# A change to a kernel

A Trainium2 kernel in raw Bass. Each change is traced through the code before it is run; then its result is given, and at the end why.

## The inputs

From the reference program:

~~~python
D_MODEL = 1024
BATCH = 1
SEQ = 256
DEPTH = 2
N_META = 16
Q_BLOCK = 128
ROPE_THETA = 500000.0
RMS_EPS = 1e-6
MLA_HEADS = 8
MLA_NOPE = 64
MLA_ROPE = 32
MLA_V = 64
MLA_Q_RANK = 384
MLA_KV_RANK = 256
DIFF_HEADS = 4
DIFF_DH = 64
DIFF_ROPE = DIFF_DH // 4
D_FF = -(-(8 * D_MODEL) // (3 * 256)) * 256
COL_Q_LAT = MLA_Q_RANK
COL_KV_LAT = MLA_KV_RANK
COL_K_ROPE = MLA_ROPE
COL_DIFF_Q = DIFF_HEADS * 2 * DIFF_DH
COL_DIFF_K = DIFF_HEADS * 2 * DIFF_DH
COL_DIFF_V = DIFF_HEADS * 2 * DIFF_DH
COL_GATE_A = D_MODEL
COL_GATE_B = D_MODEL
IN_COLS = COL_Q_LAT + COL_KV_LAT + COL_K_ROPE + COL_DIFF_Q + COL_DIFF_K + COL_DIFF_V + COL_GATE_A + COL_GATE_B
kernel_name = "hybrid_mla_diffattn_gated_block"
_drawn_inputs = setup_inputs
def setup_inputs(seed: int = 0) -> dict:
    key = jax.random.key(seed)
    ks = jax.random.split(key, 20)
    f32 = jnp.float32
    def w(k, shape, fan_in):
        return jax.random.normal(k, shape, f32) * (fan_in ** -0.5)
    def gain(k, shape):
        return 1.0 + 0.02 * jax.random.normal(k, shape, f32)
    return {
        "x": jax.random.normal(ks[0], (BATCH, SEQ, D_MODEL), f32),
        "meta_tokens": jax.random.normal(ks[1], (N_META, D_MODEL), f32),
        "norm_mix_pre": gain(ks[2], (DEPTH, D_MODEL)),
        "norm_mix_post": gain(ks[3], (DEPTH, D_MODEL)),
        "norm_ffn_pre": gain(ks[4], (DEPTH, D_MODEL)),
        "norm_ffn_post": gain(ks[5], (DEPTH, D_MODEL)),
        "w_in": w(ks[6], (DEPTH, D_MODEL, IN_COLS), D_MODEL),
        "mla_q_norm": gain(ks[7], (DEPTH, MLA_Q_RANK)),
        "mla_kv_norm": gain(ks[8], (DEPTH, MLA_KV_RANK)),
        "mla_w_uq": w(ks[9], (DEPTH, MLA_Q_RANK, MLA_HEADS * (MLA_NOPE + MLA_ROPE)), MLA_Q_RANK),
        "mla_w_ukv": w(ks[10], (DEPTH, MLA_KV_RANK, MLA_HEADS * (MLA_NOPE + MLA_V)), MLA_KV_RANK),
        "w_o_mla": w(ks[11], (DEPTH, MLA_HEADS * MLA_V, D_MODEL), MLA_HEADS * MLA_V),
        "diff_lambda": 0.1 * jax.random.normal(ks[12], (DEPTH, 4, DIFF_DH), f32),
        "diff_subln": gain(ks[13], (DEPTH, 2 * DIFF_DH)),
        "w_o_diff": w(ks[14], (DEPTH, DIFF_HEADS * 2 * DIFF_DH, D_MODEL), DIFF_HEADS * 2 * DIFF_DH),
        "w_out": w(ks[15], (DEPTH, D_MODEL, D_MODEL), D_MODEL),
        "w_gate_up": w(ks[16], (DEPTH, D_MODEL, 2 * D_FF), D_MODEL),
        "w_down": w(ks[17], (DEPTH, D_FF, D_MODEL), D_FF),
    }
def setup_inputs(seed=0):
    import zlib
    import numpy as np
    out = dict(_drawn_inputs(seed))
    spreads = {}
    factors = {'norm_ffn_post': 3.379,
     'mla_q_norm': 8.0,
     'mla_kv_norm': 7.302,
     'diff_lambda': 8.0,
     'diff_subln': 7.788}
    for name, (base, spread) in spreads.items():
        noise = np.random.default_rng([zlib.crc32(name.encode()), seed]).standard_normal(out[name].shape)
        drawn = base * np.exp(spread * noise) if base else spread * noise
        out[name] = __import__('jax').numpy.asarray(drawn.astype(out[name].dtype))
    for name, factor in factors.items():
        out[name] = (out[name] * factor).astype(out[name].dtype)
    return out
~~~

## The kernel

This version passes the check below. Parts that the changes do not touch are left out, as marked.

~~~python
import concourse.bass as bass
from concourse import mybir
from contextlib import ExitStack
import math
import numpy as np
P = 128
D_MODEL, SEQ, DEPTH, N_META = 1024, 256, 2, 16
TOK = SEQ + N_META
MLA_HEADS, NOPE, ROPE, MLA_V = 8, 64, 32, 64
Q_RANK, KV_RANK = 384, 256
DIFF_HEADS, DIFF_DH = 4, 64
DIFF_ROPE = DIFF_DH // 4
D_FF = -(-(8 * D_MODEL) // (3 * 256)) * 256
THETA, EPS = 500000.0, 1e-6
MLA_SCALE = 1.0 / math.sqrt(NOPE + ROPE)
DIFF_SCALE = 1.0 / math.sqrt(DIFF_DH)
LAM_INIT = [0.8 - 0.6 * math.exp(-0.3 * l) for l in range(DEPTH)]
MASKED = -1e30
KC = D_MODEL // P
QC, KVC = Q_RANK // P, KV_RANK // P
FC = D_FF // P
HW = NOPE + ROPE
# ... lines 23 to 26 left out
RING, RAW, AHEAD, BANKS = 8, 4, 6, 4
EXTRA = 2
# ... lines 29 to 38 left out
def first_map(u):
    return 2 * u if u < DIFF_HEADS else u + DIFF_HEADS
def token_chunks(t0):
# ... lines 42 to 48 stand in the diff
        "gate": [1] * 16, "oa": [2] * 4, "ob": [2] * 4, "out": [1] * 8, "gu": [1] * (2 * FC),
        "down": [0, 0, 0, 1] * KC}
TURNS = [("uq", 0), ("dv", 0), ("uq", 1), ("dv", 1), ("uq", 2), ("dv", 2), ("ukv", 0), ("dv", 3), ("ukv", 1)]
# ... lines 52 to 55 left out
G_MIXPRE, G_MIXPOST, G_FFNPRE, G_FFNPOST, G_Q, G_KV, G_SUB = 0, 8, 16, 24, 32, 35, 37
GAINS = 38
GAIN_COLS = 80
FIRST = 4
# ... lines 60 to 64 left out
class Plan:
    def __init__(self):
        self.slot, self.tile, self.name_of = {}, {}, []
        self.slot_done, self.tile_done = [], []
        done = 0
        for l in range(DEPTH):
            order = [(n, i) for n in ("lat", "dq", "dk") for i in range(len(ends_of(l, n)))] + TURNS
            order += [(n, i) for n in ("gate", "oa", "ob", "out", "gu", "down") for i in range(len(ends_of(l, n)))]
            for name, i in order:
                self.slot[l, name, i] = len(self.slot_done)
                for _ in range(ends_of(l, name)[i]):
                    done += 1
                    self.tile[l, name, sum(self.name_of[t] == (l, name) for t in range(len(self.name_of)))] = len(self.tile_done)
                    self.name_of.append((l, name))
                    self.tile_done.append(done)
                if ends_of(l, name)[i] == 0:
# ... lines 81 to 86 stand in the diff
            i = t - self.tile[l, name, 0]
            if name == "gu":
                b = i if i < BANKS + EXTRA else i % BANKS
# ... lines 90 to 95 left out
        self.sq0, self.add0, self.sq_place, self.sq_free = {}, {}, {}, {}
        s = a = 0
        users = []
        for l in range(DEPTH):
            for k in range(NORMS):
                if k in CHUNKS and (l or k != PRE_MIX):
# ... lines 102 to 108 stand in the diff
                        users.append(("sum", K) if last else ("add", a))
                    s += CHUNKS[k]
def build_trunk(nc: bass.Bass, xT, x_rows, first_weights, weights, lam_in, consts, gain_rows, out):
    f32, f32r, bf16 = mybir.dt.float32, mybir.dt.float32r, mybir.dt.bfloat16
    ALU, ACT, AX = mybir.AluOpType, mybir.ActivationFunctionType, mybir.AxisListType
    plan = Plan()
    ctx = ExitStack()
    with ctx:
        base = -(-nc.sbuf_base // 32) * 32
# ... lines 118 to 124 left out
        (w_raw, w_hi, w_lo, x_sb, hh, hl, y, rstd_h, rstd_q, acc, sq, rc_d, rs_d, rc_q, rs_q,
         cst, identb, maskb, small, lat, tres), at = place(base, [
            ("w_raw", [P, RAW, SLOT], f32), ("w_hi", [P, RING, SLOT], f32r), ("w_lo", [P, RING, SLOT], f32r),
            ("x_sb", [P, GAIN_COLS + KC * TOK], f32), ("h_hi", [P, KC, TOK], f32r), ("h_lo", [P, KC, TOK], f32r),
            ("y", [P, KC, TOK], f32),
            ("rstd_h", [P, TOK], f32), ("rstd_q", [P, TOK], f32), ("acc", [P, 2, TOK], f32), ("sq", [P, 2, TOK], f32),
# ... lines 131 to 137 stand in the diff
        gain = x_sb[:, 0:DEPTH * GAINS].rearrange("p (l g) -> p l g", l=DEPTH)
        rstd_kv = tres
        att0 = at
        (q_t, dqk, v_tok, gates), at = place(att0, [
            ("q_t", [P, MLA_HEADS, TOK], f32), ("dqk_t", [P, 8, TOK], f32),
            ("v_tok", [P, 3, 1024], f32), ("gates", [P, 16, TOK], f32)])
# ... lines 144 to 155 left out
        (pm,), _ = place(lat_tmp_at, [("pm", [16, 3, 256], f32)])
        (maskmb,), _ = place(gates_last_at, [("maskmb", [16, 256], bf16)])
        rot = {"dq": b_t, "dk": gates[:, 8:12, :], "uq": gates[:, 6:8, :]}
        q_rot = gates[:, 4:6, :]
# ... lines 160 to 173 left out
        cos_d, sin_d, cos_m, sin_m = (cst[:, P + TOK * i:P + TOK * (i + 1)] for i in range(4))
# ... lines 175 to 180 left out
        rec = [small[:, 32 + 12 * i:44 + 12 * i] for i in range(2)]
        mx = [small[:, 56 + 4 * i:60 + 4 * i] for i in range(2)]
        sm = [small[:, 64 + 4 * i:68 + 4 * i] for i in range(2)]
        mxm = small[0:16, 72:88]
        lamp = small[:, 92:96]
# ... lines 186 to 191 stand in the diff
        lam_raw = gates.rearrange("p a b -> p (a b)")[:, 12 * TOK:12 * TOK + 4 * DEPTH * DIFF_DH]
        ps = [ctx.enter_context(nc.psum_tensor(f"bank{i}", [P, 512], f32)) for i in range(8)]
        def sem(name):
            return ctx.enter_context(nc.semaphore(name))
        piece_in = [sem(f"piece_in{q}") for q in range(len(PIECES))]
        rows_in, row_squared = sem("rows_in"), sem("row_squared")
        piece_hi, piece_lo = sem("piece_hi"), sem("piece_lo")
        raw_in = [sem(f"raw_in{i}") for i in range(RAW)]
# ... lines 200 to 206 stand in the diff
        norm_sum, norm_std, norm_rec, norm_bc, norm_ready = (sem(n) for n in ("norm_sum", "norm_std", "norm_rec", "norm_bc", "norm_ready"))
        r_ready, h_hi, h_lo = sem("r_ready"), sem("h_hi_ready"), sem("h_lo_ready")
        lat_ready_hi, lat_ready_lo = sem("lat_hi_ready"), sem("lat_lo_ready")
        rope_in, rope_done, kr_ready = sem("rope_in"), sem("rope_done"), sem("kr_ready")
        k_copied, q_placed = sem("k_copied"), sem("q_placed")
        v_ready, v_copied = sem("v_ready"), sem("v_copied")
        v_padded, probs_padded = sem("v_padded"), sem("probs_padded")
        meta_half, meta_scores, meta_shift, meta_exp = (sem(n) for n in ("meta_half", "meta_scores", "meta_shift", "meta_exp"))
        meta_probs, meta_pt, meta_copied = sem("meta_probs"), sem("meta_pt"), sem("meta_copied")
        scores_ready, negmax_ready, exp_ready, probs_ready = (sem(n) for n in ("scores_ready", "negmax_ready", "exp_ready", "probs_ready"))
        pt_ready, pt_copied, pv_ready, out_hi, out_copied = (sem(n) for n in ("pt_ready", "pt_copied", "pv_ready", "out_hi", "out_copied"))
        od_squared, od_ready, od_hi_ready, od_lo_ready = sem("od_squared"), sem("od_ready"), sem("od_hi_ready"), sem("od_lo_ready")
        sig_ready, mix_ready, mix_hi, mix_lo = sem("sig_ready"), sem("mix_ready"), sem("mix_hi"), sem("mix_lo")
        gain_rows_in, r_turned, r_tok_ready = sem("gain_rows_in"), sem("r_turned"), sem("r_tok_ready")
        o_done, o_summed, o_biased, o_rooted, o_scaled, o_inverse, o_ready = (
            sem(n) for n in ("o_done", "o_summed", "o_biased", "o_rooted", "o_scaled", "o_inverse", "o_ready"))
        silu_done, ff_prod, ff_hi_ready, ff_lo_ready = sem("silu_done"), sem("ff_prod"), sem("ff_hi_ready"), sem("ff_lo_ready")
        block = ctx.enter_context(nc.Block())
        def piece_of(w, a, b):
# ... lines 226 to 231 stand in the diff
            return N_META if b >= 2 * DEPTH - 1 else 0
        @block.sync
        def _(sp):
            def load(n, width, i=None, per=0):
# ... lines 236 to 238 left out
                src = weights[bass.ds(m * P, P), 0:width] if i is not None else weights[m * P:(m + 1) * P, 0:width]
# ... lines 240 to 280 left out
        def _(act):
# ... lines 282 to 343 left out
            for l in range(DEPTH):
                t0, K0 = T0(l), NORMS * l
                S = lambda name, i=0: plan.slot[l, name, i]
                TL = lambda name, i=0: plan.tile[l, name, i]
# ... lines 348 to 351 left out
                for i in range(6):
                    split(S("lat") + i + HI_AHEAD)
# ... lines 354 to 360 stand in the diff
                                   scale=gain[:, l, G_Q + i:G_Q + i + 1]).then_inc(lat_ready_hi, 1)
                    if i < QC:
# ... lines 363 to 369 left out
                act.wait_ge(rope_done, 4 * l + 1)
                act.activation(k_t[64:96, :, :], krope[64:96, None, :].to_broadcast([32, MLA_HEADS, TOK]), ACT.Copy).then_inc(kr_ready, 1)
                for n in range(S("dq") + 4, S("dk") + 4):
# ... lines 373 to 385 stand in the diff
                    if g == 0:
                        act.wait_ge(v_padded, l + 1)
                    for c, (a, b) in enumerate(KEYS):
                        n = b - a
                        if g == 0:
                            act.activation(v_tok[0:n, c, 0:512], ps[4 + c][0:n, :], ACT.Copy).then_inc(v_copied, 1)
                        else:
# ... lines 393 to 402 stand in the diff
                def hi_out(u):
                    if u < DIFF_HEADS:
# ... lines 405 to 409 left out
                def pt_evac(u):
                    act.wait_ge(pt_ready, UNITS * l + u + 1)
                    b = u % 2
                    act.activation(pt[:, b, :], ps[6][:, 0:PT_COLS], ACT.Copy).then_inc(pt_copied, 1)
                for i in range(16):
                    u = i - 4
                    if u < 0:
# ... lines 417 to 428 stand in the diff
                    if u >= 1:
                        hi_out(u - 1)
# ... lines 431 to 439 left out
                        act.wait_ge(out_copied, UNITS * l + 4)
                        act.activation(b_t[:, :, t0:], od[:, :, t0:], ACT.Square).then_inc(od_squared, 1)
# ... lines 442 to 448 stand in the diff
                for i in range(2, 4):
                    split(S("oa") + i + HI_AHEAD)
                    for d in range(2 * i - 4, 2 * i - 2):
                        act.wait_ge(od_ready, DIFF_HEADS * l + d + 1)
                        act.activation(od_hi[:, d, t0:], od[:, d, t0:], ACT.Copy, scale=gsub[:, l:l + 1]).then_inc(od_hi_ready, 1)
                def square_tile(K, t, m):
# ... lines 455 to 461 stand in the diff
                        square(K, m, ps[bank_of(t)][:, t0:TOK], t0)
                def mix_split(m):
                    act.wait_ge(mix_ready, KC * l + m + 1)
                    act.activation(hh[:, m, t0:], gates[:, 8 + m, t0:], ACT.Copy).then_inc(mix_hi, 1)
# ... lines 466 to 475 left out
                def pair(j, i=None, first=False):
                    s, t = S("gu") + 2 * j, TL("gu") + 2 * j
                    per = 0 if i is None else RING
                    o = 0 if i is None else per * i
                    p = 0 if i is None else 4 * i
                    J = FC * l + j
# ... lines 482 to 488 stand in the diff
                    split(s + 1 + HI_AHEAD, i, per)
                def hi_ff(j, i=None):
# ... lines 491 to 493 left out
                    src = pbuf[:, j % 2, t0:] if i is None else pbuf[:, j % 2:j % 2 + 1, t0:]
# ... lines 495 to 518 left out
            for c in range(2):
# ... lines 520 to 524 left out
                act.wait_ge(o_biased, c + 1)
                act.activation(o_std[:, c:c + 1], o_sum[:, 2 * c + 1:2 * c + 2], ACT.Sqrt, bias=o_bias[:, c:c + 1], scale=1.0 / D_MODEL).then_inc(o_rooted, 1)
# ... lines 527 to 533 stand in the diff
                    pool.tensor_tensor(acc[:, K % 2, t0:], acc[:, K % 2, t0:], sq[:, plan.sq_place[K, c], t0:], ALU.add).then_inc(sq_added, 1)
            def rope_add(l, i, dst, src):
                if i == 0:
                    pool.wait_ge(sq_added, plan.add0[NORMS * l + NKV] + KVC - 1)
                else:
                    pool.wait_ge(rope_done, 4 * l + i)
# ... lines 540 to 548 left out
            for l in range(DEPTH):
# ... lines 550 to 552 left out
                rope_add(l, 0, krope[64:96, :], b_t[64:96, 0, :])
                pool.wait_ge(rope_done, 4 * l + 1)
# ... lines 555 to 569 stand in the diff
                def product(j, i=None):
                    o = 0 if i is None else RING * i
# ... lines 572 to 578 stand in the diff
                product(0)
                product(1)
# ... lines 581 to 587 left out
        def _(dve):
            steps = [0]
            def step(ins):
                steps[0] += 1
                ins.then_inc(dve_step, 1)
                return steps[0]
            def after(v):
                dve.wait_ge(dve_step, v)
# ... lines 596 to 608 left out
            def take(K, bank, dst, t0):
                dve.wait_ge(norm_bc, K + 1)
                dve.tensor_copy(dst[:, t0:], ps[bank][:, 64 + t0:64 + TOK]).then_inc(norm_ready, 1)
            def evac(t, dst, factor, rows=slice(0, P), t0=0):
                dve.wait_ge(pe_done, plan.tile_done[t])
                dve.tensor_tensor(dst, ps[bank_of(t)][rows, t0:TOK], factor, ALU.mult).then_inc(tile_free, 1)
            def lo_part(b, c, g, l, t0):
                dve.wait_ge(h_hi, KC * b + c + 1)
                dve.scalar_tensor_tensor(out=hl[:, c, t0:], in0=r[:, c, t0:], scalar=gain[:, l, g + c:g + c + 1],
# ... lines 618 to 641 stand in the diff
            dve.memset(eps, EPS).then_inc(const_ready, 1)
            dve.memset(ones, 1.0)
# ... lines 644 to 662 left out
            recip(PRE_MIX, 0)
            take(PRE_MIX, 7, rstd_h, 0)
            def lambda_sums():
                dve.wait_ge(lam_loaded, 16)
                dve.wait_ge(tile_free, plan.tile[0, "ukv", MLA_HEADS - 1] + 1)
                pairs = lam_raw.rearrange("p (a two d) -> p a two d", a=2 * DEPTH, two=2)
                prod = tres[:, 0:256].rearrange("p (a d) -> p a d", a=2 * DEPTH)
                after(step(dve.tensor_tensor(prod, pairs[:, :, 0, :], pairs[:, :, 1, :], ALU.mult)))
                dve.reduce_sum(lamp, prod, AX.X).then_inc(lam_ready, 1)
# ... lines 672 to 680 left out
            for l in range(DEPTH):
                t0, K0 = T0(l), NORMS * l
                S = lambda name, i=0: plan.slot[l, name, i]
                TL = lambda name, i=0: plan.tile[l, name, i]
# ... lines 685 to 695 left out
                for i in range(5):
                    c0 = t0 if i < QC else 0
                    if i >= 2 or l:
                        K = K0 + NQ if i < QC else K0 + NKV
# ... lines 700 to 714 left out
                dve.wait_ge(pe_done, plan.tile_done[t])
# ... lines 716 to 723 stand in the diff
                    if st == "dq":
                        dve.wait_ge(rope_done, 4 * l + 1)
                    for i in range(4):
                        split(S(st) + i + AHEAD)
                        t = TL(st) + i
                        dve.wait_ge(pe_done, plan.tile_done[t])
                        v = step(dve.tensor_tensor(b[:, i, c0:], ps[bank_of(t)][:, c0:TOK], rs_d[:, c0:], ALU.mult))
# ... lines 731 to 745 stand in the diff
                    if st != "ukv":
                        split(S(st, i) + AHEAD)
                    if st == "dv":
# ... lines 749 to 772 stand in the diff
                    return [(4, 0, 0), (5, 1, 2)] if u < DIFF_HEADS else [(4 + u % 2, u % 2, 0)]
                def negmax(u):
# ... lines 775 to 787 stand in the diff
                    e = unit_maps(u)[0][1]
# ... lines 789 to 792 left out
                    ins = dve.tensor_scalar(e_t[:, e, A0:A1], e_t[:, e, A0:A1], s[:, 1:2], None, ALU.mult)
# ... lines 794 to 852 left out
                K = K0 + NDIFF
# ... lines 854 to 941 left out
            for c in range(2):
# ... lines 943 to 952 left out
                for cols in halves:
                    dve.scalar_tensor_tensor(out=o_tok[:, c, cols], in0=o_tok[:, c, cols], scalar=o_rec[:, c:c + 1], in1=r_tok[:, c, cols],
                                             op0=ALU.mult, op1=ALU.add).then_inc(o_ready, 1)
        @block.tensor
        def _(pe):
            def slot_ready(n, i=None):
# ... lines 959 to 967 stand in the diff
                pe.matmul(dst, wh, hi, start=first, stop=False)
                pe.matmul(dst, wh, lo, start=False, stop=False)
                return pe.matmul(dst, wl, hi, start=False, stop=last)
            def tile(t, n, at, width, src, t0, i=None, per=0, inside=None):
                bank_free(t, i, per)
                for k, (a, b) in enumerate(src):
                    if inside and k in inside:
# ... lines 975 to 1001 stand in the diff
                        pe.wait_ge(h_hi, k + 1)
# ... lines 1003 to 1027 left out
            def sums(a, bank, col, srcs, count=True, last_ready=None):
                chunks = token_chunks(a)
                for s, src in enumerate(srcs):
                    if s:
                        last_ready()
                    for c, (t_a, _) in enumerate(chunks):
                        last = s == len(srcs) - 1 and c == len(chunks) - 1
                        mm = pe.matmul(ps[bank][:, col + c:col + c + 1], src[:, t_a:t_a + P], ones, start=s == 0 and c == 0, stop=last)
                if count:
# ... lines 1037 to 1053 stand in the diff
            def post_norm(K):
                norm_sums(K, 7, t0)
# ... lines 1056 to 1058 left out
            def norm_spread(K, bank, t0):
                pe.wait_ge(norm_rec, K + 1)
                spread(K, bank, t0)
            pe.wait_ge(warm_ready, 1)
            keep_clock(40)
            for l in range(DEPTH):
                t0, K0 = T0(l), NORMS * l
                S = lambda name, i=0: plan.slot[l, name, i]
                TL = lambda name, i=0: plan.tile[l, name, i]
                full = [(hh[:, k, :], hl[:, k, :]) for k in range(KC)]
                late = [(hh[:, k, t0:], hl[:, k, t0:]) for k in range(KC)]
                if l == 0:
# ... lines 1071 to 1084 stand in the diff
                        tile(TL(st) + i, S(st) + i, 0, P, src, c0, inside={6: latent_spreads} if (st, i) == ("dk", 3) else None)
                        if st == "dq" and i == 3:
# ... lines 1087 to 1091 left out
                for st, i in TURNS:
# ... lines 1093 to 1095 left out
                        tile(TL("dv", i), n, 0, P, full, 0)
                    elif st == "uq":
                        for j in (2 * i, 2 * i + 1):
                            tile(TL("uq", j), n, (j % 2) * QC * P, P, qsrc, t0)
                    else:
                        for h in range(4 * i, 4 * i + 4):
                            tile(TL("ukv", h), n, (h % 4) * KVC * P, P, kvsrc, 0)
# ... lines 1103 to 1111 stand in the diff
                            if g == 0:
                                mm = pe.transpose(ps[4 + c][0:b - a, s * P:(s + 1) * P], dv_t[:, s, a:b], ident)
                            else:
                                mm = pe.transpose(ps[4 + c][0:b - a, s * MLA_V:(s + 1) * MLA_V], kv_t[NOPE:, 4 * (g - 1) + s, a:b], ident[NOPE:, NOPE:])
                    mm.then_inc(v_ready, 1)
# ... lines 1117 to 1196 left out
                    tile(TL("gate") + i, S("gate") + i, 0, P, late, t0, inside=inside)
# ... lines 1198 to 1206 left out
                K = K0 + NDIFF
# ... lines 1208 to 1232 left out
                two_half_tiles("ob", src, lambda k: pe.wait_ge(od_lo_ready, DIFF_HEADS * l + k + 1))
# ... lines 1234 to 1236 left out
                    tile(TL("ob") + m, S("ob") + m // 2, (m % 2) * 4 * P, P, src, t0)
                first_tiles([(TL("out") + q, S("out") + q, late, t0) for q in range(2)], (mix_hi, mix_lo, KC * l))
                for m in range(2, KC):
                    slot_ready(S("out") + m)
# ... lines 1241 to 1251 stand in the diff
                        tile(gt + j, g0 + j, 0, P, late, t0, i=i, per=RING)
                if l == DEPTH - 1:
# ... lines 1254 to 1274 left out
            d0, g_last = S("down"), TL("gu") + 2 * FC
            def part(k, c, n):
                at, n0 = N_META + P * c, (d0 + k) % RING
                x_hi, x_lo = ff_hi[:, k, at:at + P], ff_lo[:, k, at:at + P]
                wh, wl = (w[:, n0, n * HALF:(n + 1) * HALF] for w in (w_hi, w_lo))
                dst = ps[2 * c + n][:, :]
# ... lines 1281 to 1287 stand in the diff
                for c in range(2):
                    for n in range(2):
                        mm = part(k, c, n)
                mm.then_inc(pe_done, 1)
# ... lines 1292 to 1323 left out
    plan = Plan()
# ... lines 1325 to 1334 left out
        S = lambda name, i=0: plan.slot[l, name, i]
# ... lines 1336 to 1338 left out
        for st, o in (("dq", O_DQ), ("dk", O_DK), ("dv", O_DV)):
# ... lines 1340 to 1391 left out
    ins = [nc.dram_tensor(k, v.shape, f32, kind="ExternalInput").ap() for k, v in arrays.items()]
# ... lines 1393 to 1396 left out
~~~

## The check

Each version is built for the chip and then run in the instruction-level simulator with its race detector on. The run must end, and the outputs must be finite and agree with the reference within bounds. A version can fail by a data race, a semaphore race, a deadlock, NaN or inf, wrong values, a read of memory that it has not written, or a refusal by the build. The simulator fills memory that was never written with NaN and refuses most reads of bytes that still belong to an earlier tile.

## Change 1, to the kernel above

~~~diff
--- before.py
+++ after.py
@@ -42,7 +42,7 @@
     return [c for c in CH if c[0] >= t0]
 NORMS = 7
 PRE_MIX, NQ, NKV, NDIFF, POST_MIX, PRE_FFN, POST_FFN = range(NORMS)
-PE_ADDS = {PRE_MIX, POST_MIX, PRE_FFN, POST_FFN}
+PE_ADDS = {POST_MIX, POST_FFN, NORMS + POST_MIX, NORMS + POST_FFN}
 LAST_NORM = NORMS * DEPTH - 1
 CHUNKS = {PRE_MIX: KC, NQ: QC, NKV: KVC, POST_MIX: KC, PRE_FFN: KC, POST_FFN: KC}
 ENDS = {"lat": [1] * 6, "dq": [1] * 4, "dk": [1] * 4, "dv": [1] * 4, "uq": [2, 2, 2], "ukv": [4, 4],
@@ -81,6 +81,11 @@
                     done += 1
                 self.slot_done.append(done)
         self.slots = len(self.slot_done)
+        self.emptied, counts = [], {}
+        for t, (l, name) in enumerate(self.name_of):
+            by = "act" if name == "uq" and t - self.tile[l, name, 0] >= 2 else "dve"
+            counts[by] = counts.get(by, 0) + 1
+            self.emptied.append((by, counts[by]))
         self.bank, self.before = [], []
         last = {}
         for t, (l, name) in enumerate(self.name_of):
@@ -102,7 +107,7 @@
                     K = l * NORMS + k
                     self.sq0[K], self.add0[K] = s, a
                     for c in range(1, CHUNKS[k]):
-                        last = c == CHUNKS[k] - 1 and k in PE_ADDS
+                        last = c == CHUNKS[k] - 1 and K in PE_ADDS
                         a += not last
                         self.sq_place[K, c] = len(users) % 2
                         self.sq_free[K, c] = users[-2] if len(users) >= 2 else None
@@ -131,7 +136,7 @@
             ("rcos_d", [P, TOK], f32), ("rsin_d", [P, TOK], f32), ("rcos_q", [P, TOK], f32),
             ("rsin_q", [P, TOK], f32),
             ("cst", [P, C_ALL - 512 + 128], f32), ("identb", [P, P], bf16), ("maskb", [P, P], bf16),
-            ("small", [P, 96], f32), ("lat", [P, 2, TOK], f32),
+            ("small", [P, 104], f32), ("lat", [P, 2, TOK], f32),
             ("tres", [P, TOK], f32)])
         lat_tmp_at = at - 4 * 3 * TOK
         r = x_sb[:, GAIN_COLS:].rearrange("p (k t) -> p k t", k=KC)
@@ -186,6 +191,7 @@
         idle = small[:, 90:91]
         idle_act = small[:, 91:92]
         gsub = small[:, 88:90]
+        pscale, nscale = small[:, 96:99], small[:, 99:101]
         o_sum = small[:, 8:12]
         x_sum = small[:, 56:59]
         o_bias, o_std, o_rec = small[:, 12:14], small[:, 14:16], small[:, 16:18]
@@ -200,7 +206,7 @@
         x_in = [sem(f"x_in{q}") for q in range(4)]
         id_in, tables_in, mask_in, lam_loaded, out_done = (sem(n) for n in ("id_in", "tables_in", "mask_in", "lam_loaded", "out_done"))
         hi_ready, lo_ready = sem("hi_ready"), sem("lo_ready")
-        pe_done, tile_free = sem("pe_done"), sem("tile_free")
+        pe_done, tile_free, act_free = sem("pe_done"), sem("tile_free"), sem("act_free")
         dve_step = sem("dve_step")
         warm_ready, const_ready, lam_ready, lam_exp = sem("warm_ready"), sem("const_ready"), sem("lam_ready"), sem("lam_exp")
         sq_ready, sq_added = sem("sq_ready"), sem("sq_added")
@@ -226,6 +232,9 @@
             return w[:, FIRST * P * a:FIRST * P * b].rearrange("p (s c) -> p s c", s=FIRST)
         def bank_of(t):
             return plan.bank[t]
+        def emptied(engine, t, more=0):
+            by, count = plan.emptied[t]
+            engine.wait_ge(act_free if by == "act" else tile_free, count + more)
         def T0(l):
             return 0 if l < DEPTH - 1 else N_META
         def boundary_from(b):
@@ -354,7 +363,7 @@
                     if i == 5:
                         continue
                     c0 = t0 if i < QC else 0
-                    act.wait_ge(tile_free, TL("lat") + i + 1)
+                    emptied(act, TL("lat") + i)
                     if l and i == 0:
                         act.wait_ge(pt_ready, UNITS * l)
                     act.activation(lat_hi[:, i, c0:], lat[:, i % 2, c0:], ACT.Copy,
@@ -373,13 +382,15 @@
                     split(n + HI_AHEAD)
                 for st, i in TURNS:
                     split(S(st, i) + HI_AHEAD)
-                    if (st, i) == ("dv", 2):
-                        act.wait_ge(rope_done, 4 * (l + 1))
-                        for q in range(4):
-                            act.activation(q_t[64:96, q::4, t0:], q_rot[32 * q:32 * q + 32, :, t0:], ACT.Copy).then_inc(q_placed, 1)
+                    if st == "uq" and i >= 1:
+                        for j in (2 * i, 2 * i + 1):
+                            t, h = TL("uq", j), 2 * j - 4
+                            act.wait_ge(pe_done, plan.tile_done[t])
+                            act.activation(q_t[0:NOPE, h, t0:], ps[bank_of(t)][0:NOPE, t0:TOK], ACT.Copy)
+                            act.activation(q_t[0:NOPE, h + 1, t0:], ps[bank_of(t)][NOPE:, t0:TOK], ACT.Copy).then_inc(act_free, 1)
                     if st == "ukv":
                         for h in range(4 * i, 4 * i + 4):
-                            act.wait_ge(tile_free, TL("ukv", h) + 1)
+                            emptied(act, TL("ukv", h))
                             act.activation(k_t[0:64, h, :], kv_t[0:64, h, :], ACT.Copy).then_inc(k_copied, 1)
                 def v_evac(g):
                     act.wait_ge(v_ready, 3 * l + g + 1)
@@ -393,10 +404,10 @@
                             act.activation(v_tok[0:n, c, 512 + 256 * (g - 1):768 + 256 * (g - 1)], ps[4 + c][0:n, 0:256], ACT.Copy).then_inc(v_copied, 1)
                 def exps(u):
                     maps = [(4, 0, 0), (5, 1, 2)] if u < DIFF_HEADS else [(4 + u % 2, u % 2, 0)]
-                    scale = DIFF_SCALE if u < DIFF_HEADS else MLA_SCALE
                     for m, (bank, e, s) in enumerate(maps):
                         act.wait_ge(negmax_ready, MAPS * l + first_map(u) + m + 1)
                         for part, (a, b) in enumerate(((B0, B1), (A0, A1))):
+                            scale = DIFF_SCALE if u < DIFF_HEADS else pscale[:, part:part + 1]
                             last = act.activation(e_t[:, e, a:b], ps[bank][:, a:b], ACT.Exp, bias=mx[u % 2][:, s + part:s + part + 1],
                                                   scale=scale, accum_out=sm[u % 2][:, s + part:s + part + 1])
                         last.then_inc(exp_ready, 1)
@@ -417,12 +428,16 @@
                         split(S("gate") + i + HI_AHEAD)
                         if i < 3:
                             v_evac(i)
+                            if i == 1:
+                                act.wait_ge(rope_done, 4 * (l + 1))
+                                for q in range(4):
+                                    act.activation(q_t[64:96, q::4, t0:], q_rot[32 * q:32 * q + 32, :, t0:], ACT.Copy).then_inc(q_placed, 1)
                             if i == 1 and l == 0:
                                 act.wait_ge(lam_ready, 1)
                                 act.activation(lam_e, lamp, ACT.Exp).then_inc(lam_exp, 1)
                         elif l == 0:
                             act.wait_ge(meta_shift, 1)
-                            act.activation(pm[:, 1, 0:128], pm[:, 0, 0:128], ACT.Exp, scale=MLA_SCALE)
+                            act.activation(pm[:, 1, 0:128], pm[:, 0, 0:128], ACT.Exp, scale=pscale[0:16, 2:3])
                             act.activation(pm[:, 1, 128:256], pm[:, 0, 128:256], ACT.Exp, scale=DIFF_SCALE).then_inc(meta_exp, 1)
                         continue
                     exps(u)
@@ -442,7 +457,7 @@
                 root(K0 + NDIFF, 6, 2 * DIFF_DH, t0, DIFF_HEADS, HEAD_SUMS)
                 hi_out(UNITS - 1)
                 for q in range(4):
-                    act.wait_ge(tile_free, TL("gate") + 4 * q + 4)
+                    emptied(act, TL("gate") + 4 * q + 3)
                     act.activation(gates[:, 4 * q:4 * q + 4, t0:], gates[:, 4 * q:4 * q + 4, t0:], ACT.Sigmoid).then_inc(sig_ready, 1)
                     if q % 2:
                         split(S("oa") + q // 2 + HI_AHEAD)
@@ -455,7 +470,7 @@
                     if m == KC - 2:
                         act.activation(idle_act, eps, ACT.Sqrt)
                     if m < KC - 1:
-                        act.wait_ge(tile_free, t + 1)
+                        emptied(act, t)
                         square(K, m, y[:, m, t0:], t0)
                     else:
                         act.wait_ge(pe_done, plan.tile_done[t])
@@ -482,7 +497,7 @@
                     split(s + HI_AHEAD, i, per)
                     if not first:
                         hi_ff(j - 1, i)
-                    act.wait_ge(tile_free, t + 1 + o)
+                    emptied(act, t, o)
                     if J >= 2:
                         act.wait_ge(ff_prod, J - 1 + p)
                     act.activation(sbuf_[:, j % 2, t0:], gbuf[:, j % 2, t0:], ACT.Silu).then_inc(silu_done, 1)
@@ -527,7 +542,7 @@
         @block.gpsimd
         def _(pool):
             def sum_squares(K, t0):
-                for c in range(1, CHUNKS[K % NORMS] - (K % NORMS in PE_ADDS)):
+                for c in range(1, CHUNKS[K % NORMS] - (K in PE_ADDS)):
                     pool.wait_ge(sq_ready, plan.sq0[K] + c + 1)
                     if c > 1:
                         pool.wait_ge(sq_added, plan.add0[K] + c - 1)
@@ -555,15 +570,15 @@
                 pool.memset(v_tok[:, 2, :], 0.0).then_inc(v_padded, 1)
                 pool.wait_ge(v_padded, l + 1)
                 rope_add(l, 1, dqk[:, 0:4, t0:], rot["dq"][:, :, t0:])
+                pool.wait_ge(pe_done, plan.tile_done[plan.tile[l, "ukv", MLA_HEADS - 1]])
                 rope_add(l, 2, dqk[:, 4:8, :], rot["dk"])
                 rope_add(l, 3, q_rot[:, :, t0:], rot["uq"][:, :, t0:])
                 pool.wait_ge(rope_done, 4 * (l + 1))
-                pool.wait_ge(pe_done, plan.tile_done[plan.tile[l, "ukv", MLA_HEADS - 1]])
                 if l == 0:
                     pool.memset(ptm[:, :, :], 0.0)
                 pool.memset(e_t[:, :, A1:E_COLS], 0.0).then_inc(probs_padded, 1)
                 for m in range(KC):
-                    pool.wait_ge(tile_free, plan.tile[l, "ob", m] + 1)
+                    emptied(pool, plan.tile[l, "ob", m])
                     pool.tensor_tensor(gates[:, 8 + m, t0:], gates[:, 8 + m, t0:], gates[:, m, t0:], ALU.add).then_inc(mix_ready, 1)
                 sum_squares(K0 + POST_MIX, t0)
                 sum_squares(K0 + PRE_FFN, t0)
@@ -572,7 +587,7 @@
                     p = 0 if i is None else 4 * i
                     J = FC * l + j
                     pool.wait_ge(silu_done, J + 1 + p)
-                    pool.wait_ge(tile_free, plan.tile[l, "gu", 0] + 2 * j + 2 + o)
+                    emptied(pool, plan.tile[l, "gu", 0] + 2 * j + 1, o)
                     if J >= 2:
                         pool.wait_ge(ff_lo_ready, J - 1 + p)
                     pool.tensor_tensor(pbuf[:, j % 2, t0:], sbuf_[:, j % 2, t0:], ubuf[:, j % 2, t0:], ALU.mult).then_inc(ff_prod, 1)
@@ -618,24 +633,31 @@
                                          in1=hh[:, c, t0:].bitcast(f32), op0=ALU.mult, op1=ALU.subtract).then_inc(h_lo, 1)
             def residual(b, K, gp, lp, t0):
                 parts, made = (tres, rstd_q), {}
-                for c in range(KC + 2):
-                    if c < KC:
-                        if c >= 2:
-                            dve.wait_ge(r_ready, KC * (b - 1) + c - 1)
-                        ins = dve.scalar_tensor_tensor(out=parts[c % 2][:, t0:], in0=y[:, c, t0:], scalar=gain[:, lp, gp + c:gp + c + 1],
-                                                       in1=ps[7][:, 64 + t0:64 + TOK], op0=ALU.mult, op1=ALU.mult)
-                        if c < KC - 1:
-                            made[c] = step(ins)
-                        else:
-                            ins.then_inc(norm_ready, 1)
-                    if 1 <= c <= KC:
-                        if c < KC:
-                            after(made[c - 1])
-                        else:
-                            dve.wait_ge(norm_ready, K + 1)
-                        dve.tensor_tensor(r[:, c - 1, t0:], r[:, c - 1, t0:], parts[(c - 1) % 2][:, t0:], ALU.add).then_inc(r_ready, 1)
+                def product(c):
                     if c >= 2:
-                        lo_part(b, c - 2, *nxt(b), t0)
+                        dve.wait_ge(r_ready, KC * (b - 1) + c - 1)
+                    ins = dve.scalar_tensor_tensor(out=parts[c % 2][:, t0:], in0=y[:, c, t0:], scalar=gain[:, lp, gp + c:gp + c + 1],
+                                                   in1=ps[7][:, 64 + t0:64 + TOK], op0=ALU.mult, op1=ALU.mult)
+                    if c < KC - 1:
+                        made[c] = step(ins)
+                    else:
+                        ins.then_inc(norm_ready, 1)
+                def add(c):
+                    if c < KC - 1:
+                        after(made[c])
+                    else:
+                        dve.wait_ge(norm_ready, K + 1)
+                    dve.tensor_tensor(r[:, c, t0:], r[:, c, t0:], parts[c % 2][:, t0:], ALU.add).then_inc(r_ready, 1)
+                product(0)
+                add(0)
+                product(1)
+                add(1)
+                for c in range(2, KC):
+                    product(c)
+                    lo_part(b, c - 2, *nxt(b), t0)
+                    add(c)
+                lo_part(b, KC - 2, *nxt(b), t0)
+                lo_part(b, KC - 1, *nxt(b), t0)
             def nxt(b):
                 return (G_FFNPRE, b // 2) if b % 2 else (G_MIXPRE, b // 2)
             dve.memset(x_sum, 0.0)
@@ -716,8 +738,17 @@
                 v = step(dve.tensor_tensor(b_t[64:96, 0, :], ps[bank_of(t)][64:96, 0:TOK], rs_q[64:96, :], ALU.mult))
                 evac(t, krope[64:96, :], rc_q[64:96, :], rows=slice(64, 96))
                 after(v)
-                dve.wait_ge(tile_free, t + 1)
+                emptied(dve, t)
                 dve.stream_shuffle(b_t[64:96, 0, :], b_t[64:96, 0, :], swap_m).then_inc(rope_in, 1)
+                def query_scales(K, n):
+                    dve.wait_ge(norm_rec, K + 1)
+                    col = rec[K % 2]
+                    step(dve.tensor_scalar(pscale[:, 0:1], col[:, n - 1:n], MLA_SCALE, None, ALU.mult))
+                    v = step(dve.tensor_scalar(pscale[:, 1:2], col[:, n - 2:n - 1], MLA_SCALE, None, ALU.mult))
+                    if n == 3:
+                        dve.tensor_scalar(pscale[:, 2:3], col[:, 0:1], MLA_SCALE, None, ALU.mult)
+                    after(v)
+                    dve.tensor_scalar(nscale, pscale[:, 0:2], -1.0, None, ALU.mult).then_inc(norm_ready, 1)
                 for st, base_c in (("dq", 0), ("dk", 4)):
                     c0 = t0 if st == "dq" else 0
                     b = rot[st]
@@ -731,15 +762,13 @@
                         evac(t, dqk[:, base_c + i, c0:], rc_d[:, c0:], t0=c0)
                         if st == "dq" and i == 3:
                             recip(K0 + NQ, t0)
+                            query_scales(K0 + NQ, len(token_chunks(t0)))
                             recip(K0 + NKV, 0)
                         if st == "dk" and i == 3:
-                            take(K0 + NQ, 7, rstd_q, t0)
                             take(K0 + NKV, 6, rstd_kv, 0)
                             dve.wait_ge(norm_ready, K0 + NKV + 1)
-                            v = step(dve.tensor_tensor(rc_q[:, t0:], rstd_q[:, t0:], cos_m[:, t0:], ALU.mult))
-                            v = step(dve.tensor_tensor(rs_q[:, t0:], rstd_q[:, t0:], sin_m[:, t0:], ALU.mult))
                     after(v)
-                    dve.wait_ge(tile_free, TL(st) + 4)
+                    emptied(dve, TL(st) + 3)
                     dve.stream_shuffle(b[:, :, c0:], b[:, :, c0:], swap_d).then_inc(rope_in, 1)
                 dve.wait_ge(kr_ready, l + 1)
                 for st, i in TURNS:
@@ -749,24 +778,19 @@
                         evac(TL("dv", i), dv_t[:, i, :], rstd_h[:, :])
                         if i == 0:
                             after(products)
-                            dve.wait_ge(tile_free, TL("uq", 1) + 1)
+                            emptied(dve, TL("uq", 1))
                             dve.stream_shuffle(rot["uq"][:, :, t0:], rot["uq"][:, :, t0:], swap_m).then_inc(rope_in, 1)
                     elif st == "ukv":
                         for h in range(4 * i, 4 * i + 4):
                             evac(TL("ukv", h), kv_t[:, h, :], rstd_kv[:, :])
                             if h == 4 * i:
                                 split(S(st, i) + AHEAD)
-                    else:
-                        for j in (2 * i, 2 * i + 1):
+                    elif i == 0:
+                        for j in range(2):
                             t = TL("uq", j)
                             dve.wait_ge(pe_done, plan.tile_done[t])
-                            if j < 2:
-                                products = step(dve.tensor_tensor(rot["uq"][:, j, t0:], ps[bank_of(t)][:, t0:TOK], rs_q[:, t0:], ALU.mult))
-                                evac(t, q_rot[:, j, t0:], rc_q[:, t0:], t0=t0)
-                            else:
-                                h = 2 * j - 4
-                                dve.tensor_tensor(q_t[0:NOPE, h, t0:], ps[bank_of(t)][0:NOPE, t0:TOK], rstd_q[0:NOPE, t0:], ALU.mult)
-                                evac(t, q_t[0:NOPE, h + 1, t0:], rstd_q[NOPE:, t0:], rows=slice(NOPE, P), t0=t0)
+                            products = step(dve.tensor_tensor(rot["uq"][:, j, t0:], ps[bank_of(t)][:, t0:TOK], sin_m[:, t0:], ALU.mult))
+                            evac(t, q_rot[:, j, t0:], cos_m[:, t0:], t0=t0)
                 def gate(i):
                     evac(TL("gate") + i, gates[:, i, t0:], rstd_h[:, t0:], t0=t0)
                 def unit_maps(u):
@@ -775,13 +799,15 @@
                     U = UNITS * l + u
                     if U >= 2:
                         dve.wait_ge(probs_ready, U - 1)
-                    scale = DIFF_SCALE if u < DIFF_HEADS else MLA_SCALE
                     for m, (bank, e, s) in enumerate(unit_maps(u)):
                         dve.wait_ge(scores_ready, MAPS * l + first_map(u) + m + 1)
                         dve.reduce_max(mx[u % 2][:, s:s + 1], ps[bank][:, B0:B1], AX.X)
                         v = step(dve.reduce_max(mx[u % 2][:, s + 1:s + 2], ps[bank][:, A0:A1], AX.X))
                         after(v)
-                        dve.tensor_scalar(mx[u % 2][:, s:s + 2], mx[u % 2][:, s:s + 2], -scale, None, ALU.mult).then_inc(negmax_ready, 1)
+                        if u < DIFF_HEADS:
+                            dve.tensor_scalar(mx[u % 2][:, s:s + 2], mx[u % 2][:, s:s + 2], -DIFF_SCALE, None, ALU.mult).then_inc(negmax_ready, 1)
+                        else:
+                            dve.tensor_tensor(mx[u % 2][:, s:s + 2], mx[u % 2][:, s:s + 2], nscale, ALU.mult).then_inc(negmax_ready, 1)
                 def probs(u):
                     M = MAPS * l + first_map(u)
                     s = sm[u % 2]
@@ -959,9 +985,9 @@
                 pe.wait_ge(lo_ready, n + 1 + (0 if i is None else RING * i))
             def bank_free(t, i=None, per=0):
                 if i is not None:
-                    pe.wait_ge(tile_free, t - BANKS + 1 + per * i)
+                    emptied(pe, t - BANKS, per * i)
                 elif plan.before[t] is not None:
-                    pe.wait_ge(tile_free, plan.before[t] + 1)
+                    emptied(pe, plan.before[t])
             def block(t, n, at, width, hi, lo, t0, first, last, ahead=0):
                 dst = ps[bank_of(t + ahead)][0:width, t0:TOK]
                 wh, wl = (w[:, n % RING, at:at + width] for w in (w_hi, w_lo))
@@ -975,27 +1001,27 @@
                         inside[k]()
                     mm = block(t, n, at + k * width, width, a, b, t0, k == 0, k == len(src) - 1, ahead=0 if i is None else per)
                 mm.then_inc(pe_done, 1)
-            def first_tiles(tiles, ready, before=None, spread_factors=None):
+            def first_tiles(tiles, ready):
                 if tiles[0][1]:
                     slot_ready(tiles[-1][1])
                 bank_free(max((t for t, *_ in tiles), key=lambda t: -1 if plan.before[t] is None else plan.before[t]))
                 hi_sem, lo_sem, base = ready
-                for k in range(KC):
-                    if before and k in before:
-                        before[k]()
-                    pe.wait_ge(hi_sem, base + k + 1)
-                    for j, (t, n, src, t0) in enumerate(tiles):
-                        if spread_factors and k == KC - 1 and j == 2:
-                            spread_factors()
-                        for q, w in enumerate((w_hi, w_lo)):
-                            pe.matmul(ps[bank_of(t)][:, t0:TOK], w[:, n % RING, k * P:(k + 1) * P], src[k][0],
-                                      start=k == 0 and q == 0, stop=False)
+                def low(k):
                     pe.wait_ge(lo_sem, base + k + 1)
                     for t, n, src, t0 in tiles:
                         mm = pe.matmul(ps[bank_of(t)][:, t0:TOK], w_hi[:, n % RING, k * P:(k + 1) * P], src[k][1],
                                        start=False, stop=k == KC - 1)
                         if k == KC - 1:
                             mm.then_inc(pe_done, 1)
+                for k in range(KC):
+                    pe.wait_ge(hi_sem, base + k + 1)
+                    for t, n, src, t0 in tiles:
+                        for q, w in enumerate((w_hi, w_lo)):
+                            pe.matmul(ps[bank_of(t)][:, t0:TOK], w[:, n % RING, k * P:(k + 1) * P], src[k][0],
+                                      start=k == 0 and q == 0, stop=False)
+                    if k:
+                        low(k - 1)
+                low(KC - 1)
             def start_tiles(src):
                 for i, (a, b) in enumerate(PIECES):
                     for k in range(a, b):
@@ -1037,17 +1063,17 @@
                     mm.then_inc(norm_sum, 1)
             def norm_sums(K, bank, t0):
                 k = K % NORMS
-                pe.wait_ge(sq_added, plan.add0[K] + CHUNKS[k] - 1 - (k in PE_ADDS))
+                pe.wait_ge(sq_added, plan.add0[K] + CHUNKS[k] - 1 - (K in PE_ADDS))
                 before = K - 1 if k == NKV else K
                 if before > 0:
                     pe.wait_ge(norm_ready, before)
-                parts = [acc[:, K % 2, :]] + ([sq[:, plan.sq_place[K, CHUNKS[k] - 1], :]] if k in PE_ADDS else [])
+                parts = [acc[:, K % 2, :]] + ([sq[:, plan.sq_place[K, CHUNKS[k] - 1], :]] if K in PE_ADDS else [])
                 sums(t0, bank, 0, parts, last_ready=lambda: pe.wait_ge(sq_ready, plan.sq0[K] + CHUNKS[k]))
             def spread(K, bank, t0, col=0, count=True):
                 for c, (a, _) in enumerate(token_chunks(t0)):
                     mm = pe.transpose(ps[bank][:, 64 + a:64 + a + P], rec[K % 2][:, col + c:col + c + 1].to_broadcast([P, P]), ident)
                 if count:
-                    mm.then_inc(norm_bc, 1)
+                    mm.then_inc(norm_bc, int(count))
             def keep_clock(n):
                 for _ in range(n):
                     pe.matmul(ps[6][:, 0:P], identb[:, :], identb[:, :], start=True, stop=True)
@@ -1071,14 +1097,14 @@
                     start_tiles(full)
                 else:
                     first_tiles([(TL("lat") + q, S("lat") + q, *((late, t0) if q < QC else (full, 0))) for q in range(BANKS)],
-                                (h_hi, h_lo, KC * 2 * l), {KC - 1: lambda: norm_sums(K0 + PRE_MIX, 7, 0)},
-                                lambda: norm_spread(K0 + PRE_MIX, 7, 0))
+                                (h_hi, h_lo, KC * 2 * l))
+                first_norm = {4: first_spread} if l == 0 else {0: lambda: norm_sums(K0 + PRE_MIX, 7, 0), 4: lambda: norm_spread(K0 + PRE_MIX, 7, 0)}
                 for i in range(4, 6):
                     slot_ready(S("lat") + i)
-                    tile(TL("lat") + i, S("lat") + i, 0, P if i < 5 else HW, full, 0, inside={4: first_spread} if (l, i) == (0, 5) else None)
+                    tile(TL("lat") + i, S("lat") + i, 0, P if i < 5 else HW, full, 0, inside=first_norm if i == (4 if l else 5) else None)
                 def latent_spreads():
-                    norm_spread(K0 + NQ, 7, t0)
-                    norm_spread(K0 + NKV, 6, 0)
+                    pe.wait_ge(norm_rec, K0 + NKV + 1)
+                    spread(K0 + NKV, 6, 0, count=2)
                 for st, src, c0 in (("dq", late, t0), ("dk", full, 0)):
                     for i in range(4):
                         slot_ready(S(st) + i)
@@ -1103,9 +1129,11 @@
                 def v_transposes(g):
                     if g == 0:
                         pe.wait_ge(norm_ready, K0 + NKV + 1)
-                        pe.wait_ge(tile_free, TL("dv", 3) + 1)
+                        emptied(pe, TL("dv", 3))
+                        for b in range(BANKS, BANKS + EXTRA):
+                            emptied(pe, max(t for t in range(TL("gate")) if plan.bank[t] == b))
                     else:
-                        pe.wait_ge(tile_free, TL("ukv", 4 * g - 1) + 1)
+                        emptied(pe, TL("ukv", 4 * g - 1))
                         pe.wait_ge(v_copied, 9 * l + 3 * g)
                     for c, (a, b) in enumerate(KEYS):
                         for s in range(4):
@@ -1241,11 +1269,10 @@
                     tile(TL("out") + m, S("out") + m, 0, P, late, t0)
                 post_norm(K0 + POST_MIX)
                 g0, gt = S("gu"), TL("gu")
-                first_tiles([(gt + q, g0 + q, late, t0) for q in range(BANKS)], (h_hi, h_lo, KC * (2 * l + 1)),
-                            {KC - 1: lambda: norm_sums(K0 + PRE_FFN, 7, t0)}, lambda: norm_spread(K0 + PRE_FFN, 7, t0))
+                first_tiles([(gt + q, g0 + q, late, t0) for q in range(BANKS)], (h_hi, h_lo, KC * (2 * l + 1)))
                 for j in range(4, 4 + RING):
                     slot_ready(g0 + j)
-                    tile(gt + j, g0 + j, 0, P, late, t0)
+                    tile(gt + j, g0 + j, 0, P, late, t0, inside={0: lambda: norm_sums(K0 + PRE_FFN, 7, t0), 4: lambda: norm_spread(K0 + PRE_FFN, 7, t0)} if j == 4 else None)
                 with pe.Fori(1, 5) as i:
                     for j in range(4, 4 + RING):
                         slot_ready(g0 + j, i)
@@ -1281,7 +1308,7 @@
                 pe.matmul(dst, x_hi, wh, start=k == 0, stop=False)
                 pe.matmul(dst, x_hi, wl, start=False, stop=False)
                 return pe.matmul(dst, x_lo, wh, start=False, stop=k == FC - 1)
-            pe.wait_ge(tile_free, g_last)
+            emptied(pe, g_last - 1)
             for k in range(FC - TAIL):
                 slot_ready(d0 + k)
                 pe.wait_ge(ff_lo_ready, FC * (DEPTH - 1) + k + 1)
~~~

### Trace

1. Hunks in order.
- `PE_ADDS` becomes absolute norms {4, 6, 11, 13}.
- `Plan.emptied` holds (engine, count) per tile.
- `last` uses `K`.
- `small` grows 96 to 104 columns; `pscale` is 96:99, `nscale` 99:101.
- New semaphore `act_free` and helper `emptied`.
- ACT evacuates uq tiles 2..5 into `q_t`; the `q_placed` copies move to gate step 1.
- `exps` and the meta exp take `pscale`.
- Waits on `tile_free` in ACT, Pool, DVE and PE become `emptied`.
- Pool waits for the last ukv tile before `rope_add` 2.
- `residual` is reordered.
- `query_scales` replaces the take of NQ; uq uses `cos_m`/`sin_m`.
- `negmax` uses `nscale`.
- `first_tiles` delays the low part; norm sums and spreads move into later tiles; `norm_bc` rises by 2 once.
- `v_transposes(0)` gains waits on banks 4 and 5.

2. Tile counts. Layer 0 has lat 6, dq 4, dk 4, so tiles 0..13. TURNS gives uq0 = 14, 15; dv0 = 16; uq1 = 17, 18; dv1 = 19; uq2 = 20, 21; dv2 = 22; ukv 0..3 = 23..26; dv3 = 27; ukv 4..7 = 28..31. The test `t - self.tile[l, name, 0] >= 2` sees offsets 0, 1, 3, 4, 6, 7 for uq. Four tiles (17, 18, 20, 21) go to "act", exactly those ACT empties under `st == "uq" and i >= 1`. The interleaving does no harm.

3. ACT evacuation. Each tile waits `pe_done`, copies partitions 0..63 and 64..127 of one bank, and increments `act_free` on the second copy. The ACT queue is strict FIFO, and both copies read PSUM and write fp32 SBUF, which is legal. PE meets `emptied(pe, plan.before[t])` with the matching engine. `first_tiles` waits only for the greatest predecessor; its printed users (lat of layer 1, out, gu) come well after any uq tile, so one engine's count covers them.

4. The Fori. `emptied(pe, t - BANKS, per * i)` gives the DVE count plus 8i; every gu tile is emptied by DVE, eight per trip. The first trip (i = 1) and the last (i = 4) shift by 8 and 32. This agrees.

5. Which waits on `tile_free` keep the old numbering? The printed, unchanged `lambda_sums` has `dve.wait_ge(tile_free, plan.tile[0, "ukv", MLA_HEADS - 1] + 1)`. By step 2 that is 31 + 1 = 32. After ukv 7, DVE formerly had 32 increments. It now has 32 - 4 = 28, and the four others are on `act_free`. The plan itself gives ("dve", 28) for tile 31.

6. Can 28 still reach 32 before that wait blocks? Only `evac` on DVE raises `tile_free` in this stretch, so the waiting engine is the only one able to satisfy it. Gates 0..3 would have to be evacuated ahead of the call. The call is in lines left out. ACT's side is printed: at gate step `i == 1` in layer 0 it does `act.wait_ge(lam_ready, 1)`, after `v_evac(1)` and the placement copies of `q_rot`. The function writes its product into `tres`, which is `rstd_kv`, whose last use is ukv 7, so the old wait allows a call directly after that tile. A call after ukv 7 or after gates 0, 1 or 2 leaves the count at 28 to 31, and DVE stops for ever; ACT then stops on `lam_ready`. Only after the evacuation of gate 3 does the count stand at 32. The place is not printed, so this is strong but not proved.

7. Query scaling. `recip` of NQ raises `norm_rec`; `query_scales` waits K + 1, writes `pscale[:, 0]` from the last chunk and `pscale[:, 1]` from the one before, waits with `after(v)`, then writes `nscale`. `mx` column 0 is the B range and column 1 the A range, matching parts 0 and 1 in `exps`. The scale is positive, so the maximum of raw scores remains the right shift. For `n == 3` column 2 takes chunk 0, read by the meta exp only when `l == 0`, where t0 = 0. That exp waits on `meta_shift`, whose producer is in lines left out. The `exps` read is ordered by `negmax_ready`.

8. Norm counters. `norm_ready` gets 1 from `query_scales` and 1 from the NKV take, as before. `norm_bc` rises by 2 on the single spread, so `take` of K0 + NKV meets its K + 1. PE no longer spreads NQ, and nothing printed waits for that spread alone.

9. `residual`. c = 0 and 1 do product then add. At c = 2, `product` waits for add 0, then `lo_part` 0, then add 2. At c = 7, `norm_ready` rises on the product and add 7 waits for it. ACT's high part needs only `r_ready` of the same chunk. In `first_tiles`, high k precedes low k - 1 and the last low closes it. No cycle.

10. Moved norm sums. K = 7, 5 and 12 now have seven Pool adds and one part; `last`, `sum_squares` and `norm_sums` all test the absolute K. In gu the sums stand in tile 4, which has bank 4 by `i < BANKS + EXTRA`, so it does not wait for gu tiles 0..3. For lat 4 of layer 1 the bank assignment is in left-out lines, so whether its `bank_free` depends on the unready norm is undecided.

11. `v_transposes(0)`: it waits for dv 3 and for the last users of banks 4 and 5 by engine; `norm_ready` covers the read of bank 6. These close. The placement copies of `q_rot` at gate step 1 precede the `lam_ready` wait on ACT; PE's wait for `q_placed` is in left-out lines.

12. Weighing. The arithmetic, both norm counters and the new scales hold where printed. The stale wait for 32 against an attainable 28 is the one definite disagreement, and is met in layer 0 on every schedule if `lambda_sums` runs before gate 3, as ACT's need for it at step 1 suggests. The forecast is a deadlock, with doubt because the call site is unseen.

Verdict before the run: it deadlocks (chance of passing: 38 in 100).

### Result

The version deadlocked.

~~~text
DeadlockException: Deadlock detected!
simulate(): machine quiescent with 62 timeline(s) still parked — deadlock:
  core 0 I-1886: parked on SemWait { wait: SyncWait { sync_type: semaphore, id: 125, ant_name: Some("tile_free"), wait_mode: sem_ge_imm, wait_value: Some(53), wait_reg: None }, receive_overhead_ns: 35 }
  core 0 I-2382: parked on SemWait { wait: SyncWait { sync_type: semaphore, id: 125, ant_name: Some("tile_free"), wait_mode: sem_ge_imm, wait_value: Some(32), wait_reg: None }, receive_overhead_ns: 7 }
[cut]
~~~

## Trying a fix

Steps 5 and 6 found it: the message's `tile_free` wait for 32 is the one in `lambda_sums`; only 28 increments stand after ukv 7. The wait for 53 is likely Pool's on ob 0, downstream: 57 tiles less four. The repair must supply tile 31's own count, through `emptied`.

~~~diff
--- before.py
+++ after.py
@@ -687,5 +687,5 @@
             def lambda_sums():
                 dve.wait_ge(lam_loaded, 16)
-                dve.wait_ge(tile_free, plan.tile[0, "ukv", MLA_HEADS - 1] + 1)
+                emptied(dve, plan.tile[0, "ukv", MLA_HEADS - 1])
                 pairs = lam_raw.rearrange("p (a two d) -> p a two d", a=2 * DEPTH, two=2)
                 prod = tres[:, 0:256].rearrange("p (a d) -> p a d", a=2 * DEPTH)
~~~

DVE now waits for 28, which its own evacuation of ukv 7 supplies, so the product still follows the last read of `rstd_kv` and `lam_ready` can rise. No other printed wait keeps the old numbering, and no space is added. What remains is the risk of a fault hidden behind this stop: the later `q_placed` copies, the moved norm sums, or a left-out wait. A pass is more likely than not. Chance of passing: 77 in 100.

The patched version passed the check.

The pass confirms that the stale count was the only fault the check meets. The patched version was not run on a chip. The patch cures the fault: the wait still follows the evacuation of ukv 7, adds no order, and gives up no part of the change. The tries' placing of the wait for 53 at Pool's ob 0 is a reading, marked likely. The moved norm sums and `q_placed` copies passed together, and no run tested them alone.

## Why change 1 failed

A wait must count only increments made on its own semaphore; the rule comes from the kernel's own counting. Before the change DVE emptied every tile up to ukv 7 and raised `tile_free` once for each, so tile index plus one was the true count. A chip would hang too (not run); the Trainium skill's "Debugging Trainium Hangs" names unsatisfiable semaphore waits as a usual cause.

The trace in hindsight. The forecast was right and by the real cause; steps 5 and 6 decided it. Step 6 rested on the call site of `lambda_sums`, which is left out; the parked wait shows that it comes before the evacuation of gate 3, the fourth gate. Step 10's bank of lat tile 4 and step 11's unseen wait on `q_placed` stay open in the print, though the patched version keeps both and passes.

To carry over. When a change moves some increments of a counting semaphore to a second semaphore, search the unchanged code for every wait that still computes its value from the old numbering, and compare that value with the increments the semaphore can have received by then.
